# A change to a kernel

A Trainium2 kernel in raw Bass. Each change is traced through the code before it is run; then its result is given, and at the end why.

## The inputs

From the reference program:

~~~python
D_MODEL = 1024
BATCH = 1
SEQ = 256
DEPTH = 2
HEAD_DIM = 64
ROPE_THETA = 500000.0
ROPE_FRAC = 4
EPS = 1e-6
Q_BLOCK = 128
A_WIDTH = D_MODEL // 2
A_GROUPS = 4
A_GDIM = A_WIDTH // A_GROUPS
A_CHUNK = 128
B_HEADS = 8
B_QK_DIM = 32
B_V_DIM = 2 * B_QK_DIM
B_WIDTH = B_HEADS * B_V_DIM
C_WIDTH = D_MODEL // 2
C_KERNEL = 31
D_HEADS = 8
D_KV_GROUPS = 2
D_WIDTH = D_HEADS * HEAD_DIM
CMP_BLOCK = 32
CMP_STRIDE = 16
CMP_HIDDEN = 2 * HEAD_DIM
SLC_BLOCK = 64
SLC_TOPK = 16
WINDOW = 512
MEM_TOKENS = 256
M_HEADS = 4
M_WIDTH = M_HEADS * HEAD_DIM
MIX_WIDTH = A_WIDTH + B_WIDTH + M_WIDTH
EVEN_SPLITS = (A_WIDTH, A_WIDTH, A_WIDTH,
               2 * B_HEADS * B_QK_DIM, 2 * B_HEADS * B_QK_DIM, B_WIDTH, B_WIDTH,
               M_WIDTH, M_WIDTH)
ODD_SPLITS = (C_WIDTH, C_WIDTH, C_WIDTH,
              D_WIDTH, 6 * D_KV_GROUPS * HEAD_DIM, 3 * D_HEADS, D_WIDTH,
              M_WIDTH, M_WIDTH)
EVEN_IN = sum(EVEN_SPLITS)
ODD_IN = sum(ODD_SPLITS)
DEPTH_2 = 1
def setup_inputs(seed=0):
    out = dict(first_inputs(seed))
    for name, value in second_inputs(seed + 1).items():
        if name != "x":
            out[name + "_2"] = value
    return out
def setup_inputs(seed=0):
    import zlib
    import numpy as np
    out = dict(_drawn_inputs(seed))
    spreads = {}
    factors = {'mem_norm': 8.0,
     'l0_a_vnorm': 5.371,
     'l0_b_qnorm': 3.176,
     'l0_b_knorm': 3.023,
     'l0_b_lk1': 3.407,
     'l0_b_lq2': 200.0,
     'l0_b_subln': 3.843,
     'l0_m_qnorm': 8.0,
     'l0_m_knorm': 8.0,
     'l1_c_conv_b': 4.896,
     'l1_c_norm': 3.642,
     'l1_d_qnorm': 8.0,
     'l1_d_knorm': 8.0,
     'l1_d_cmp_pos_k': 21.539,
     'l1_d_cmp_pos_v': 31.072,
     'l1_m_qnorm': 8.0,
     'l1_m_knorm': 8.0,
     'norm1_w_2': 4.024,
     'merge_gate_b_2': 8.0,
     'ret_gn_w_2': 21.809,
     'lru_conv_b_2': 20.762,
     'lru_b_r_2': 49.715,
     'lru_b_i_2': 41.483,
     'norm2_w_2': 13.13,
     'ffn_conv_b_2': 19.313,
     'norm_f_w_2': 22.813}
    for name, (base, spread) in spreads.items():
        noise = np.random.default_rng([zlib.crc32(name.encode()), seed]).standard_normal(out[name].shape)
        drawn = base * np.exp(spread * noise) if base else spread * noise
        out[name] = __import__('jax').numpy.asarray(drawn.astype(out[name].dtype))
    for name, factor in factors.items():
        out[name] = (out[name] * factor).astype(out[name].dtype)
    return out
~~~

## The kernel

This version passes the check below. Parts that the changes do not touch are left out, as marked.

~~~python
from contextlib import ExitStack
from itertools import chain
import numpy as np
import concourse.bass as bass
from concourse import mybir
F32 = mybir.dt.float32
F32R = mybir.dt.float32r
I32 = mybir.dt.int32
ALU = mybir.AluOpType
ACT = mybir.ActivationFunctionType
AX_X = mybir.AxisListType.X
P = 128
S = 256
T = S // P
D = 1024
KT = D // P
CH = 512
HC = CH // 2
HALF = KT * HC
QUARTER = HALF // 2
# ... lines 21 to 27 stand in the diff
GELU_C = 0.7978845608028654
GELU_A = 0.044715
# ... lines 30 to 36 left out
EARLY = [("ident", P), ("causal", 3 * P), ("tril_t", P), ("cos0", 2 * 4), ("sin0", 2 * 4),
         ("mem_norm", KT), ("l0_norm", KT), ("a_vnorm", 512), ("a_bs", 4), ("a_ws_t", 512),
# ... lines 39 to 52 left out
def both_of(names):
    return [(n, h) for n in names for h in range(2)]
L0_FILL = ["a_v", "a_u", "a_g", "b_g"]
FILL = [both_of(L0_FILL), both_of(["c_g", "d_g"])]
FILL_UNITS = [20, 28]
CONV_END = 5
TURN_AT = {6: 0, 9: 1}
# ... lines 60 to 82 stand in the diff
        self.index = {n: i for i, n in enumerate(names)}
        self.after = {}
# ... lines 85 to 87 left out
    def claim(self, eng, name):
        turn = self.index[name] // len(self.full)
        if turn > 0:
            eng.wait_ge(self.free[self.slot(name)], turn)
    def arrived(self, eng, name):
        eng.wait_ge(self.full[self.slot(name)], self.index[name] // len(self.full) + 1)
    def read(self, eng, name):
        eng.wait_ge(self.free[self.slot(name)], self.index[name] // len(self.full) + 1)
# ... lines 96 to 100 left out
class Milestones:
    def __init__(self, sem, names):
        self.sem, self.names, self.done = sem, names, 0
    def mark(self, ins, name, eng):
        assert self.names[self.done] == name, (self.names[self.done], name)
        self.done += 1
        ins.then_inc(self.sem, 1)
        eng.wait_ge(self.sem, self.done)
    def wait(self, eng, name):
        eng.wait_ge(self.sem, self.names.index(name) + 1)
class Chain:
    def __init__(self, eng, sem):
        self.eng, self.sem, self.count = eng, sem, 0
    def __call__(self, ins):
        self.count += 1
        ins.then_inc(self.sem, 1)
        self.eng.wait_ge(self.sem, self.count)
# ... lines 118 to 134 left out
UNITS0 = [Unit("mem", h) for h in range(4)] + [Unit("diff", h, m) for h in range(8) for m in range(2)]
# ... lines 136 to 141 left out
    before = fill_after(i - 1, layer) // KT if i else 0
# ... lines 143 to 169 left out
def build(nc, early_d, late_d, positions_d, x_d, mem_d, blocks_d, out_d):
    e_at, e_width = offsets(EARLY)
    l_at, l_width = offsets(LATE)
    half_index = {h: i for i, h in enumerate(HALVES)}
    whole_index = {h: i for i, h in enumerate(WHOLE)}
    late_index = {h: i for i, h in enumerate(LATE_WHOLE)}
    half_done, whole_done, late_done = {}, {}, {}
    with ExitStack() as ctx:
        def sb(name, shape, dt=F32):
            return ctx.enter_context(nc.sbuf_tensor(name, shape, dt))
        def sem(name):
            return ctx.enter_context(nc.semaphore(name))
        x = sb("x", [P, T, D])
# ... lines 183 to 192 stand in the diff
        with ExitStack() as block_2:
            w_late = block_2.enter_context(nc.sbuf_tensor("w_late", [P, LATE_WHOLE_SLOTS, HALF], F32))
        y_t = (sb("y_hi", [P, KT, S], F32R), sb("y_lo", [P, KT, S], F32R))
        raw = sb("raw", [P, RAW_SLOTS, QUARTER])
# ... lines 197 to 199 left out
        mk_t = attention[:, 2048:3072].rearrange("p (l a s) -> p l a s", l=2, a=2)
        mq_t = attention[:, 3072:3584].rearrange("p (a s) -> p a s", a=2)
        late = attention[:, 0:l_width]
        positions = sb("positions", [P, T], I32)
        cos2 = sb("cos2", [P, T * 64])
        sin2 = sb("sin2", [P, T * 64])
# ... lines 206 to 209 left out
        q_t = sb("q_t", [P, 4, S])
        k_t = sb("k_t", [P, 4, S])
        logits = sb("logits", [P, 3, 512])
        gate_tmp = logits[:, 2, :].rearrange("p (t n) -> p t n", t=T)
# ... lines 214 to 243 left out
        def E(name, rows_=P):
            at, width = e_at[name]
            return early[0:rows_, at:at + width]
# ... lines 247 to 257 left out
        ident = E("ident")
        ws_masked = E("a_ws_t")
# ... lines 260 to 270 stand in the diff
        src_lo = Milestones(sem("src_lo"), [f"ffn{j}" for j in range(2 * FFN_STEPS)])
        src_hi = Milestones(sem("src_hi"), SRC)
# ... lines 273 to 275 left out
        n_units = len(UNITS0) + len(UNITS1)
        score = Ring([sem(f"score_full{i}") for i in range(3)], [sem(f"score_free{i}") for i in range(3)],
                     list(range(len(UNITS0))) + [("out0", 2), ("out0", 3)] + list(range(len(UNITS0), n_units))
# ... lines 279 to 282 left out
        normed = Milestones(sem("normed"), ["mem", "x0", "mk0", "q", "k", "mq0", "a_v", "y_m0", "y_a0", "y_b",
# ... lines 284 to 288 left out
        mean_ready = Milestones(sem("mean_ready"), [n for n, _ in NORMS])
        rstd_ready = Milestones(sem("rstd_ready"), [n for n, _ in NORMS])
# ... lines 291 to 293 left out
        gate_m = Milestones(sem("gate_m"), [0, 1])
# ... lines 295 to 299 left out
        x_ready = Milestones(sem("x_ready"), ["x1"] + [f"x{l}_{c}" for l in (2, 3) for c in range(4)] + ["final0", "final1"])
# ... lines 301 to 304 left out
        sin_args, sin_ready = sem("sin_args"), sem("sin_ready")
# ... lines 306 to 313 left out
        conv_gate, conv_gelu = sem("conv_gate"), sem("conv_gelu")
        down_done = sem("down_done")
# ... lines 316 to 348 stand in the diff
            for name in names:
                xpose.read(eng, name)
        def chunk_read(eng, name):
            for half in range(2):
                proj.read(eng, (name, half))
        norm_level = {}
        pv_after = {}
        def conv_tap(f, tap):
            return E("conv_w")[:, 31 * f + tap:31 * f + tap + 1], conv_in[f][:, tap:tap + S], conv_out[:, f, :]
        block_ = ctx.enter_context(nc.Block())
        @block_.tensor
        def _(pe):
            begun, begun_whole, begun_late = [0], [0], [0]
            def begin(half):
# ... lines 363 to 368 left out
                else:
                    assert half_index[half] == begun[0]
                    begun[0] += 1
                wait_half(pe, half)
            def ends(half, sem_, value):
                if half in whole_index:
                    whole_done[whole_index[half]] = (sem_, value)
                elif half in late_index:
                    late_done[late_index[half]] = (sem_, value)
# ... lines 378 to 384 stand in the diff
            def full_value(ring, name):
# ... lines 386 to 392 left out
            def pick(pair, *at):
                return [part[at] for part in pair]
            def rows_piece(name, half, src, cols=HC):
                proj.claim(pe, (name, half))
                begin((name, half))
                w = half_view((name, half))
                for t in range(T):
                    for k in range(KT):
                        mm = products(psum[:, PROJ_BANK + proj.slot((name, half)), t * HC:t * HC + cols],
                                      src(k, t) if callable(src) else pick(src, slice(None), k, slice(t * P, (t + 1) * P)),
                                      pick(w, slice(None), k, slice(0, cols)), k == 0, k == KT - 1)
                        if t == T - 1 and k == KT - 1:
                            fill(proj, mm, (name, half))
                            ends((name, half), *full_value(proj, (name, half)))
                        if k % 2 == 1:
                            yield
# ... lines 409 to 423 left out
            def project(name, src, cols=(HC, HC)):
                for half in range(2):
                    for _ in rows_piece(name, half, src, cols[half]):
                        pass
# ... lines 428 to 524 left out
            project("kv0", mem_t)
            normed.wait(pe, "x0")
# ... lines 527 to 544 stand in the diff
            turned(pe, "q0", "q1", "mk0")
            chunk_read(pe, "b_v")
            chunk_read(pe, "kv0")
            def operands0(u):
                if u.kind == "mem":
                    r, j = 64 * (u.head % 2), u.head // 2
                    return (mq_t[r:r + 64, j, :], mk_t[r:r + 64, 0, j, :],
                            lambda kb: mkv[:, 0, kb, 256 + 64 * u.head:320 + 64 * u.head])
                r, j = 32 * ((2 * u.head + u.sub) % 4), u.head // 2
                return (q_t[r:r + 32, j, :], k_t[r:r + 32, j, :],
                        lambda kb: rows[:, kb, 2560 + 64 * u.head:2624 + 64 * u.head])
            def layer_units(layer, units, base, operands, filler, ahead=lambda i: None):
                n, issued = len(units), 0
                pair_scores(base, units[0:2], operands)
                for i in range(n + 2):
                    while issued < fill_after(i, layer):
                        next(filler, None)
                        issued += 1
                    if 1 <= i <= n:
                        ahead(i - 1)
                        unit_turn(base + i - 1, units[i - 1])
                    if i % 2 == 1 and i + 1 < n:
                        pair_scores(base + i + 1, units[i + 1:i + 3], operands)
                    if i >= 2:
# ... lines 569 to 575 stand in the diff
                xpose.claim(pe, f"z{t}")
# ... lines 577 to 811 left out
            for i in range(FFN_STEPS):
                project_features(f"up_g{i}", h_t)
                project_features(f"up_v{i}", h_t)
# ... lines 815 to 818 left out
        def _(sp):
            for t in range(T):
                if t > 0:
                    sp.wait_ge(loaded["mem"], 16)
                sp.dma_start(rows[:, t, 0:D], mem_d[t * P:(t + 1) * P, :]).then_inc(loaded["mem"], 16)
# ... lines 824 to 838 stand in the diff
                                 ).then_inc(late_landed[j % LATE_WHOLE_SLOTS], 16)
# ... lines 840 to 851 stand in the diff
            sp.wait_ge(stored, 16 * T)
        @block_.scalar
        def _(act):
            link = Chain(act, act_chain)
            split = [0]
            def split_to(n):
                while split[0] < min(n, len(HALVES)):
# ... lines 859 to 866 stand in the diff
                                             ACT.Copy).then_inc(w_hi_ready, 1)
                    split[0] += 1
            def arrive(ring, name):
                split_to(ring.after[name] + LEAD)
                ring.arrived(act, name)
            def settle(ring, name):
                split_to(ring.after[name] + LEAD)
# ... lines 874 to 878 left out
            def source_hi(name, dst, gain):
# ... lines 880 to 883 left out
                else:
                    for a in range(2):
                        ins = nc.scalar.activation(dst[:, a, :], bank[:, a * S:(a + 1) * S], ACT.Copy,
                                                   scale=gain[:, a:a + 1])
                src_hi.mark(ins, name, act)
            def source(name, dst, gain):
                arrive(xpose, name)
                bank = psum[:, XPOSE_BANK + xpose.slot(name), :]
                if isinstance(gain, float):
                    ins = nc.scalar.activation(dst, bank.rearrange("p (a s) -> p a s", a=2), ACT.Copy, scale=gain)
                else:
                    for a in range(2):
                        ins = nc.scalar.activation(dst[:, a, :], bank[:, a * S:(a + 1) * S], ACT.Copy,
                                                   scale=gain[:, a:a + 1])
                xpose.freed(ins, name, act)
            def even_sources(names, dst, gain):
                for j in (0, 2):
                    source(f"{names}{j}", dst[:, 2 * j:2 * j + 2, :], gain[:, 2 * j:2 * j + 2])
            def sources_hi(names, dst, gain):
                for j in range(4):
                    source_hi(f"{names}{j}", dst[0][:, 2 * j:2 * j + 2, :], gain[:, 2 * j:2 * j + 2])
# ... lines 905 to 916 left out
            def part_squares(name, c):
                x_ready.wait(act, f"{name}_{c}")
# ... lines 919 to 925 left out
            def copy_chunk(name, dst, cols=(HC, HC)):
                for half in range(2):
                    arrive(proj, (name, half))
                    c = slice(half * HC, half * HC + cols[half])
                    proj.freed(nc.scalar.activation(
                        dst[:, :, c], bank_of((name, half)).rearrange("p (t n) -> p t n", t=T)[:, :, 0:cols[half]],
                        ACT.Copy), (name, half), act)
# ... lines 933 to 941 left out
            def unit_evac(i, u):
                arrive(xpose, ("unit", i))
                if i >= 2:
                    split_to(pv_after[i - 2] + LEAD)
# ... lines 946 to 951 left out
            act.wait_ge(loaded["early"], 16)
# ... lines 953 to 960 stand in the diff
            copy_chunk("b_q", rows[:, :, 1536:2048])
# ... lines 962 to 975 stand in the diff
                if p >= 2:
                    settle(proj, FILL[layer][p - 2])
# ... lines 978 to 980 left out
                else:
                    fill_act.mark(nc.scalar.activation(act_tmp[:, p_tmp, :], src, ACT.Tanh, scale=0.5),
# ... lines 983 to 987 left out
            def layer_units(layer, units, base, extra=lambda i: None):
                n = len(units)
                for i in range(n + 2):
                    if i < n:
                        unit_exp(base + i, units[i])
                        for p in pieces_at(i, layer):
                            gelu = layer == 0 and p < 4
                            fill_half(layer, p, FILL[layer][p], gelu)
                            if gelu:
                                fill_tanh(layer, p)
                    if 1 <= i <= n:
                        unit_evac(base + i - 1, units[i - 1])
                    extra(i)
            layer_units(0, UNITS0, 0)
# ... lines 1002 to 1007 stand in the diff
            even_sources("x1_", h_whole[0], E("l1_norm"))
            for half in range(2):
                arrive(proj, ("c_b", half))
                proj.freed(nc.scalar.activation(rows[:, half, 3584:4096], bank_of(("c_b", half)), ACT.Tanh, scale=0.5),
                           ("c_b", half), act)
            source("mk1", mk_t[:, 1], 1.0)
            copy_chunk("d_q", rows[:, :, 0:512])
            copy_chunk("dkv1", rows[:, :, 512:1024])
            for j in range(2):
                source(f"dq{j}", q_t[:, 2 * j:2 * j + 2, :], -64 ** -0.5)
            copy_chunk("m_qg1", rows[:, :, 1536:2048])
            gate_m.mark(nc.scalar.activation(gate_tmp[:, :, :], rows[:, :, 1792:2048], ACT.Tanh, scale=0.5), 1, act)
            for j in range(2):
                source(f"dk{j}", k_t[:, 2 * j:2 * j + 2, :], 1.0)
            for j, name in enumerate("kv"):
                arrive(xpose, f"hid_{name}")
                hid_tanh.mark(nc.scalar.activation(act_tmp[0:2 * N_CMP, j, 0:P],
                                                   psum[0:2 * N_CMP, XPOSE_BANK + xpose.slot(f"hid_{name}"), 0:P],
                                                   ACT.Tanh, scale=0.5), name, act)
            copy_chunk("dkv2", rows[:, :, 1024:1304], (HC, 24))
            nc.scalar.activation(gates[:, :, :], rows[:, :, 1280:1304], ACT.Tanh, scale=0.5).then_inc(gates_tanh, 1)
            act.wait_ge(gates_tanh, 1)
# ... lines 1030 to 1035 stand in the diff
                    act.wait_ge(yc_tanh, 1)
            layer_units(1, UNITS1, len(UNITS0), gate_conv)
            source("ya1_0", y_whole[0][:, 0:2, :], 0.25)
            source("ym1", h_whole[0][:, 0:2, :], 0.5)
            act.dma_start(late, late_d).then_inc(loaded["late"], 16)
# ... lines 1041 to 1049 stand in the diff
                for half in halves:
                    arrive(proj, (name, half))
# ... lines 1052 to 1054 left out
            copy_features("x_lru0", 3072, 0)
            copy_features("x_lru1", 3072, 2)
            copy_chunk("r_q", rows[:, :, 0:512])
            copy_chunk("r_k", rows[:, :, 512:1024])
            copy_features("y_lru0", 2048, 0, ACT.Gelu_apprx_tanh)
# ... lines 1060 to 1066 left out
            for b in range(4):
# ... lines 1068 to 1078 left out
                for j in range(2):
                    f = 2 * b + j
                    link(nc.scalar.activation(tile_of(0, f), tile_of(3072, f), ACT.Exp,
                                              scale=decay_coef[:, 1, f:f + 1], bias=decay_coef[:, 1, f:f + 1]))
                    ins = nc.scalar.activation(tile_of(3072, f), tile_of(3072, f), ACT.Tanh,
                                               scale=decay_coef[:, 0, f:f + 1], bias=decay_coef[:, 0, f:f + 1])
# ... lines 1085 to 1091 left out
            nc.scalar.activation(rows[:, :, 3072:4096], rows[:, :, 3072:4096], ACT.Sqrt, scale=0.25).then_inc(lru_root, 1)
# ... lines 1093 to 1096 left out
            def gate_tanh(b, half):
# ... lines 1098 to 1102 left out
                nc.scalar.activation(act_tmp[:, n % 2, :], bank_of(use), ACT.Tanh, scale=0.5).then_inc(g_tanh, 1)
# ... lines 1104 to 1118 left out
            for name in MIX_ORDER[0:4]:
# ... lines 1120 to 1123 left out
                for half in range(2):
                    use = (name, half)
                    arrive(proj, use)
                    for a in range(2):
                        f = 4 * b + 2 * half + a
                        ins = nc.scalar.activation(
                            tile_of((1024, 2048)[c], f), bank_of(use)[:, a * S:(a + 1) * S], ACT.Tanh,
                            scale=0.5, bias=half_bias[:, (2 + c) * KT + f:(2 + c) * KT + f + 1])
# ... lines 1132 to 1138 left out
            for i in range(FFN_STEPS):
                for half in range(2):
                    split_to(proj.after[(f"up_g{i}", half)] + LEAD)
                    act.wait_ge(conv_gate, 2 * i + half + 1)
                    part = rows[:, i % 2, 512 * half:512 * (half + 1)]
                    nc.scalar.activation(part, part, ACT.Gelu_apprx_tanh).then_inc(conv_gelu, 1)
# ... lines 1145 to 1156 left out
        def _(vec):
            link = Chain(vec, vec_chain)
            V = nc.vector
            split = [0]
            def split_to(n):
                split[0] = max(split[0], min(n, len(HALVES)))
# ... lines 1163 to 1184 left out
            def source(name, dst, gain):
                arrive(xpose, name)
                bank = psum[:, XPOSE_BANK + xpose.slot(name), :]
                if isinstance(gain, float):
                    ins = V.tensor_scalar(dst, bank.rearrange("p (a s) -> p a s", a=2), gain, None, ALU.mult)
                else:
                    for a in range(2):
                        ins = V.tensor_scalar(dst[:, a, :], bank[:, a * S:(a + 1) * S], gain[:, a:a + 1], None, ALU.mult)
                xpose.freed(ins, name, vec)
            def odd_sources(names, dst, gain):
                for j in (1, 3):
                    source(f"{names}{j}", dst[:, 2 * j:2 * j + 2, :], gain[:, 2 * j:2 * j + 2])
            def sources_lo(names, pair, gain):
                for j in range(4):
                    source_lo(f"{names}{j}", pair, 2 * j, gain[:, 2 * j:2 * j + 2])
# ... lines 1200 to 1205 stand in the diff
                n = mean_ready.names.index(name)
                norm_level[name] = split[0]
                mean_ready.mark(V.tensor_scalar(mean_sq[0:sums.shape[0], n % 2, 0:NORMS[n][1]], sums,
                                                factor * factor / count, EPS, ALU.mult, ALU.add), name, vec)
# ... lines 1210 to 1213 left out
            def scale_from(name, sums, count, factor=1.0, between=None):
# ... lines 1215 to 1224 stand in the diff
            def group_squares(src):
                p, a, g, d = src.shape
# ... lines 1227 to 1270 left out
            def turn_in(name, dst, factor=None):
                arrive(xpose, name)
                src = psum[:, XPOSE_BANK + xpose.slot(name), :].rearrange("p (a s) -> p a s", a=2)
                if factor is None:
                    ins = V.tensor_copy(dst, src)
                else:
                    ins = V.tensor_scalar(dst, src, factor, None, ALU.mult)
                xpose.freed(ins, name, vec)
# ... lines 1279 to 1292 left out
            link(V.memset(lam_tmp[:, :], 0.0))
            norm_rows("mem", rows, rows)
# ... lines 1295 to 1301 stand in the diff
            for j, (a, b) in enumerate((("b_lq1", "b_lk1"), ("b_lq2", "b_lk2"))):
                link(V.tensor_tensor(scratch[:, 0:32], E(a), E(b), ALU.mult))
# ... lines 1304 to 1323 left out
            def recurrence_rate():
# ... lines 1325 to 1328 left out
                V.tensor_copy(lam_exp_in[:, :], scratch[:, 4 * KT:5 * KT]).then_inc(lam_neg, 1)
# ... lines 1330 to 1341 left out
                link(V.scalar_tensor_tensor(acc, acc, 2.0, scratch[:, 5 * KT:6 * KT], ALU.mult, ALU.add))
# ... lines 1343 to 1345 left out
            def angles():
                vec.wait_ge(loaded["positions"], 16)
                pos_f, ang, turns = rope_tmp[:, 0, 0:T], rope_tmp[:, 1, :], rope_tmp[:, 2, :]
# ... lines 1349 to 1364 stand in the diff
                chunk_settled(f"kv{l}")
                normed.mark(grouped_norm(f"mk{l}", heads(mkv[:, l], 0, 4, 64), E(f"m{l}_knorm")), f"mk{l}", vec)
            memory_keys(0)
            vec.wait_ge(lam_exp, 1)
# ... lines 1369 to 1388 stand in the diff
                if u.kind == "cmp":
                    link(V.tensor_tensor(bank[:, 0:u.width], bank[:, 0:u.width], E("cmp_mask"), ALU.add))
                elif u.causal:
                    corners = [v.rearrange("p (b k) -> p b k", k=P)[:, 0:3:2, :] for v in (bank[:, 0:3 * P], E("causal"))]
# ... lines 1393 to 1401 left out
            def unit_out(i, u, dst, factor, first):
# ... lines 1403 to 1409 left out
                part = dst[:, :, 64 * u.head:64 * (u.head + 1)]
# ... lines 1411 to 1426 left out
            def layer_units(layer, units, base, place, piece, extra):
                n = len(units)
                for i in range(n + 3):
                    if i < n:
                        unit_max(base + i, units[i])
                    if i >= 3:
                        unit_out(base + i - 3, units[i - 3], *place(units[i - 3]))
                    if i < n:
                        for p in pieces_at(i, layer):
                            piece(p)
                    extra(i)
            FILL0_COL = {"a_v": 512, "a_u": 0, "a_g": 1024, "b_g": 3072}
            def piece0(p):
                name, t = L0_FILL[p // 2], p % 2
# ... lines 1441 to 1444 left out
            def place0(u):
# ... lines 1446 to 1452 stand in the diff
                    if AV_NORM_AT[i] == 3:
                        normed.mark(ins, "a_v", vec)
            layer_units(0, UNITS0, 0, place0, piece0, extra0)
# ... lines 1456 to 1473 left out
            def residual(layer):
                for c in range(4):
# ... lines 1476 to 1478 left out
                    part = x[:, :, c * HC:(c + 1) * HC]
# ... lines 1480 to 1528 left out
            gate_m.wait(vec, 1)
# ... lines 1530 to 1601 left out
            layer_units(1, UNITS1, len(UNITS0), place1, piece1, extra1)
            normed.mark(V.tensor_tensor(rows[:, :, 2560:3072], rows[:, :, 2560:3072], rows[:, :, 3072:3584], ALU.mult),
                        "y_d", vec)
            source("ya1_1", y_whole[0][:, 2:4, :], 0.25)
# ... lines 1606 to 1614 stand in the diff
            link(V.tensor_scalar(half_bias[:, 2 * KT:], L("merge_b"), 0.5, None, ALU.mult))
# ... lines 1616 to 1632 left out
            vec.wait_ge(sin_ready, 1)
# ... lines 1634 to 1707 left out
            for name, c0 in (("lru_o", 2048), ("ret_o", 1024)):
                for b in range(2):
                    for half in range(2):
# ... lines 1711 to 1713 left out
                        part = pair_of(c0, i)
# ... lines 1715 to 1717 left out
            for b in range(2):
                for half in range(2):
                    use = (f"mix_out{b}", half)
                    arrive(proj, use)
                    part = x[:, :, b * CH + half * HC:b * CH + (half + 1) * HC]
# ... lines 1723 to 1727 left out
            for i in range(FFN_STEPS):
# ... lines 1729 to 1747 left out
                for half in range(2):
# ... lines 1749 to 1758 left out
                    k = 4 * (i % 2) + 2 * half
# ... lines 1760 to 1769 stand in the diff
                    part = x[:, t, half * CH:(half + 1) * CH]
                    ins = V.tensor_tensor(part, psum[:, 4 + 2 * t + half, :], part, ALU.add)
# ... lines 1772 to 1778 left out
        def _(pool):
# ... lines 1780 to 1797 stand in the diff
                mean_ready.wait(pool, name)
# ... lines 1799 to 1913 left out
~~~

## The check

Each version is built for the chip and then run in the instruction-level simulator with its race detector on. The run must end, and the outputs must be finite and agree with the reference within bounds. A version can fail by a data race, a semaphore race, a deadlock, NaN or inf, wrong values, a read of memory that it has not written, or a refusal by the build. The simulator fills memory that was never written with NaN and refuses most reads of bytes that still belong to an earlier tile.

## Change 1, to the kernel above

~~~diff
--- before.py
+++ after.py
@@ -21,7 +21,6 @@
 LO_COLS = 256
 RAW_SLOTS = 4
 SPLIT_SLOTS = 3
-WHOLE_SLOTS = 2 * SPLIT_SLOTS - 1
 LEAD = 2
 EPS = 1e-6
 FAR = 1e30
@@ -60,23 +59,34 @@
 AV_NORM_AT = {7: 0, 8: 1, 10: 2, 11: 3}
 YC_NORM_AT = {11: 0, 12: 1, 13: 2, 14: 3}
 YC_GATE = 16
+LOW_BESIDE_NORM = {"q": both_of(["m_qg0"]), "k": [("b_v", 1)]}
 BESIDE_NORM = {"dq": 3, "dk": 2, "mq1": 3, "kc": 4}
 CONV_IN = [(n, half) for half in range(2) for n in ("c_b", "c_a")]
 MIX_ORDER = ["gate_r0", "gate_r1", "gate_l0", "gate_l1", "lru_o0", "lru_o1", "ret_o0", "ret_o1"]
 def out_halves(layer):
     return [(f"out{layer}_r", 0)] + [(f"out{layer}", c) for c in range(4)]
-WHOLE = (both_of(["kv0", "b_q", "b_k", "m_qg0", "b_v"] + L0_FILL) + out_halves(0)
+L0_SPLIT = both_of(["b_q", "b_k", "m_qg0", "b_v"] + L0_FILL)
+WHOLE = (both_of(["kv0"]) + out_halves(0)
          + both_of(["kv1"]) + CONV_IN + both_of(["d_q", "dkv1", "m_qg1", "cmp_w1", "dkv2", "c_g", "d_g"]) + out_halves(1))
-HALVES = (both_of(["x_lru0", "x_lru1", "r_q", "r_k", "y_lru0", "y_lru1", "r_v0", "r_v1", "g_ret0", "g_ret1"]
+HALVES = (L0_SPLIT + both_of(["x_lru0", "x_lru1", "r_q", "r_k", "y_lru0", "y_lru1", "r_v0", "r_v1", "g_ret0", "g_ret1"]
                  + MIX_ORDER[0:4] + ["ret_o0", "ret_o1"])
           + both_of([f"{n}{i}" for i in range(FFN_STEPS) for n in ("up_g", "up_v")][0:2])
           + [h for i in range(1, FFN_STEPS) for h in both_of([f"up_g{i}", f"up_v{i}", f"down{i - 1}"])]
           + both_of([f"down{FFN_STEPS - 1}"]))
+MEM_BLOCK = 8
+WHOLE_RING = [9, 4, 5, 6, 7]
+WHOLE_BLOCK = [9, 0] + [WHOLE_RING[j % len(WHOLE_RING)] for j in range(len(WHOLE) - 2)]
+WHOLE_TURN = [WHOLE_BLOCK[:j].count(b) for j, b in enumerate(WHOLE_BLOCK)]
+def split_slot(j):
+    return (j + 2) % SPLIT_SLOTS
+def whole_ahead(j):
+    return max([i for i in range(j) if WHOLE_BLOCK[i] == WHOLE_BLOCK[j]], default=None)
 LATE_WHOLE = both_of(["lru_w", "lru_o0", "lru_o1", "mix_out0", "mix_out1"])
 LATE_WHOLE_SLOTS = 2
 BESIDE_LRU = [("y_lru1", 1), ("r_v0", 0), ("r_v0", 1), ("r_v1", 0)]
 LATE_BESIDE = {("r_q", 0): (0, 1), ("g_ret1", 0): (2, 3), ("ret_o0", 1): (4,), ("ret_o1", 0): (5,), ("ret_o1", 1): (6, 7),
                ("up_g0", 1): (8, 9)}
+VECTOR_LO = [("b_k", 1), ("m_qg0", 0), ("m_qg0", 1), ("b_v", 1), HALVES[-1]]
 class Ring:
     def __init__(self, full, free, names):
         self.full, self.free, self.names = full, free, names
@@ -183,10 +193,8 @@
         h_rows = sb("h_rows", [P, T, D])
         rows = sb("rows", [P, T, 4096])
         with ExitStack() as first_layers:
-            h_whole, y_whole = ([first_layers.enter_context(nc.sbuf_tensor(n, [P, KT, S], F32))]
-                                for n in ("h_whole", "y_whole"))
-            mem_t = [first_layers.enter_context(nc.sbuf_tensor("mem_t", [P, KT, S], F32))]
-            w_whole = first_layers.enter_context(nc.sbuf_tensor("w_whole", [P, WHOLE_SLOTS, HALF], F32))
+            first = first_layers.enter_context(nc.sbuf_tensor("first", [P, 10, HALF], F32))
+            h_whole, y_whole, mem_t = ([first[:, b, :].rearrange("p (k s) -> p k s", k=KT)] for b in (0, 1, MEM_BLOCK))
         h_t = (sb("h_hi", [P, KT, S], F32R), sb("h_lo", [P, KT, S], F32R))
         w_parts = [sb(f"w_{n}{i}", [P, HALF], F32R) for i in range(SPLIT_SLOTS) for n in ("hi", "lo")]
         w_hi, w_lo = w_parts[0::2], w_parts[1::2]
@@ -260,11 +268,11 @@
         loaded = {n: sem(f"{n}_loaded") for n in ("early", "mem", "x", "positions", "late")}
         quarter_landed = [sem(f"quarter_landed{i}") for i in range(RAW_SLOTS)]
         late_landed = [sem(f"late_landed{i}") for i in range(LATE_WHOLE_SLOTS)]
-        whole_landed = [sem(f"whole_landed{i}") for i in range(WHOLE_SLOTS)]
+        whole_landed = {b: sem(f"whole_landed{b}") for b in sorted(set(WHOLE_BLOCK))}
         w_hi_ready = sem("w_hi_ready")
         w_lo_ready = sem("w_lo_ready")
-        w_lo_last = sem("w_lo_last")
-        SRC = ([f"x2_{j}" for j in range(4)] + [f"ret_y{j}" for j in range(4)]
+        w_lo_vector = sem("w_lo_vector")
+        SRC = ([f"x0_{j}" for j in range(4)] + [f"x2_{j}" for j in range(4)] + [f"ret_y{j}" for j in range(4)]
                + [f"x3_{j}" for j in range(4)] + [f"ffn{j}" for j in range(2 * FFN_STEPS)])
         src_full = Milestones(sem("src_full"), ["cmp", "xc", "lru_y"] + [f"mix{i}" for i in range(4)]
                               + [f"ffn{j}" for j in range(2 * FFN_STEPS)])
@@ -316,33 +324,36 @@
         out_ready = sem("out_ready")
         vec_chain, act_chain, pool_chain = sem("vec_chain"), sem("act_chain"), sem("pool_chain")
         stored = sem("stored")
+        def low_parts(q):
+            mine = HALVES[q // 2] in VECTOR_LO
+            ahead = sum((h in VECTOR_LO) == mine for h in HALVES[:q // 2])
+            return (w_lo_vector if mine else w_lo_ready), 2 * ahead + q % 2 + 1
         def wait_half(eng, half):
             if half in whole_index:
-                turn, i = divmod(whole_index[half], WHOLE_SLOTS)
-                eng.wait_ge(whole_landed[i], 32 * (turn + 1))
+                j = whole_index[half]
+                eng.wait_ge(whole_landed[WHOLE_BLOCK[j]], 32 * (WHOLE_TURN[j] + 1))
             elif half in late_index:
                 turn, i = divmod(late_index[half], LATE_WHOLE_SLOTS)
                 eng.wait_ge(late_landed[i], 32 * (turn + 1))
-            elif half == HALVES[-1]:
-                eng.wait_ge(w_lo_last, 2)
             else:
-                eng.wait_ge(w_lo_ready, 2 * (half_index[half] + 1))
+                eng.wait_ge(*low_parts(2 * half_index[half] + 1))
         def split_part(w, q):
-            return w[q // 2 % SPLIT_SLOTS][:, q % 2 * QUARTER:(q % 2 + 1) * QUARTER]
+            return w[split_slot(q // 2)][:, q % 2 * QUARTER:(q % 2 + 1) * QUARTER]
         def half_view(half, cols=HC):
             if half in whole_index:
-                parts = [w_whole[:, whole_index[half] % WHOLE_SLOTS, :]]
+                parts = [first[:, WHOLE_BLOCK[whole_index[half]], :]]
             elif half in late_index:
                 parts = [w_late[:, late_index[half] % LATE_WHOLE_SLOTS, :]]
             else:
-                parts = [w[half_index[half] % SPLIT_SLOTS][:, :] for w in (w_hi, w_lo)]
+                parts = [w[split_slot(half_index[half])][:, :] for w in (w_hi, w_lo)]
             return [w.rearrange("p (k n) -> p k n", n=cols) for w in parts]
-        def slot_left(eng, part):
-            if part > 0:
-                last = max(j for j in whole_done if j % WHOLE_SLOTS == part - 1)
-                eng.wait_ge(*whole_done[last])
-            else:
-                eng.wait_ge(*whole_done[whole_index[("kv1", 1)]])
+        def block_left(eng, block):
+            eng.wait_ge(*whole_done[max(j for j, b in enumerate(WHOLE_BLOCK) if b == block)])
+        def slot_left(eng, j, part):
+            if len(L0_SPLIT) <= j < len(L0_SPLIT) + SPLIT_SLOTS:
+                block = 2 + 2 * split_slot(j) + part
+                if block in WHOLE_RING:
+                    block_left(eng, block)
         def out_ring(c):
             return (proj, PROJ_BANK) if c < 2 else (score, SCORE_BANK)
         def turned(eng, *names):
@@ -378,7 +389,9 @@
                 else:
                     half_done[half_index[half]] = (sem_, value)
             def level():
-                return begun[0] if begun[0] else -LEAD
+                if begun[0] <= len(L0_SPLIT):
+                    return min(begun[0], len(L0_SPLIT) - LEAD) if begun[0] else -LEAD
+                return begun[0]
             def fill(ring, mm, name):
                 ring.filled(mm, name)
                 ring.after[name] = level()
@@ -527,18 +540,18 @@
             for j in range(4):
                 turn_pair(f"x0_{j}", lambda a, t: h_rows[:, t, (2 * j + a) * P:(2 * j + a + 1) * P])
             turned(pe, "x0_2", "x0_3")
-            project("b_q", h_whole)
+            project("b_q", h_t)
             normed.wait(pe, "mk0")
             turn_pair("mk0", lambda a, t: mkv[:, 0, t, a * P:(a + 1) * P])
-            project("b_k", h_whole)
+            project("b_k", h_t)
+            project("m_qg0", h_t)
             normed.wait(pe, "q")
             for j in range(2):
                 turn_pair(f"q{j}", lambda a, t: rows[:, t, 1536 + (2 * j + a) * P:1536 + (2 * j + a + 1) * P])
-            project("m_qg0", h_whole)
+            project("b_v", h_t)
             normed.wait(pe, "k")
             for j in range(2):
                 turn_pair(f"k{j}", lambda a, t: rows[:, t, 2048 + (2 * j + a) * P:2048 + (2 * j + a + 1) * P])
-            project("b_v", h_whole)
             normed.wait(pe, "mq0")
             turn_pair("mq0", lambda a, t: rows[:, t, 3584 + a * P:3584 + (a + 1) * P])
             turned(pe, "k0", "k1", "mq0")
@@ -569,7 +582,7 @@
                         unit_values(base + i - 2, units[i - 2], operands(units[i - 2])[2])
                 for _ in filler:
                     pass
-            layer_units(0, UNITS0, 0, operands0, (s for name, half in FILL[0] for s in rows_piece(name, half, h_whole)))
+            layer_units(0, UNITS0, 0, operands0, (s for name, half in FILL[0] for s in rows_piece(name, half, h_t)))
             pe.wait_ge(ws_ready, 1)
             normed.wait(pe, "a_v")
             for t in range(T):
@@ -824,15 +837,25 @@
             sp.dma_start(early[:, :], early_d).then_inc(loaded["early"], 16)
             sp.dma_start(x[:, :, :], x_d.rearrange("(t p) d -> p t d", p=P)).then_inc(loaded["x"], 16)
             sp.dma_start(positions[:, :], positions_d).then_inc(loaded["positions"], 16)
-            for j in range(len(WHOLE)):
-                if j >= WHOLE_SLOTS:
-                    sp.wait_ge(*whole_done[j - WHOLE_SLOTS])
+            def load_whole(j):
+                ahead, block = whole_ahead(j), WHOLE_BLOCK[j]
+                if ahead is not None:
+                    sp.wait_ge(*whole_done[ahead])
+                elif 2 <= block < MEM_BLOCK:
+                    last = max(i for i in range(len(L0_SPLIT)) if split_slot(i) == (block - 2) // 2)
+                    sp.wait_ge(*half_done[last])
                 for n in range(2):
-                    sp.dma_start(w_whole[:, j % WHOLE_SLOTS, n * QUARTER:(n + 1) * QUARTER],
-                                 blocks_d[2 * j + n]).then_inc(whole_landed[j % WHOLE_SLOTS], 16)
+                    sp.dma_start(first[:, block, n * QUARTER:(n + 1) * QUARTER],
+                                 blocks_d[2 * j + n]).then_inc(whole_landed[block], 16)
+            for j in range(2):
+                load_whole(j)
             def load_late(j):
                 if j >= LATE_WHOLE_SLOTS:
                     sp.wait_ge(*late_done[j - LATE_WHOLE_SLOTS])
+                elif j == 0:
+                    sp.wait_ge(*whole_done[whole_index[("kv1", 1)]])
+                else:
+                    block_left(sp, 9)
                 for n in range(2):
                     sp.dma_start(w_late[:, j % LATE_WHOLE_SLOTS, n * QUARTER:(n + 1) * QUARTER],
                                  blocks_d[2 * (len(WHOLE) + len(HALVES) + j) + n]
@@ -840,12 +863,18 @@
             late_at = {half_index[h]: js for h, js in LATE_BESIDE.items()}
             for q in range(2 * len(HALVES)):
                 if q >= RAW_SLOTS:
-                    sp.wait_ge(w_lo_ready, q - RAW_SLOTS + 1)
+                    sp.wait_ge(*low_parts(q - RAW_SLOTS))
                 sp.dma_start(raw[:, q % RAW_SLOTS, :],
                              blocks_d[2 * len(WHOLE) + q]).then_inc(quarter_landed[q % RAW_SLOTS], 16)
                 if q % 2 == 1:
                     for j in late_at.get(q // 2, ()):
                         load_late(j)
+                if q == 2 * len(L0_SPLIT) - 1:
+                    for j in range(2, whole_index[("out1_r", 0)]):
+                        load_whole(j)
+                if q == 2 * len(L0_SPLIT) + RAW_SLOTS - 1:
+                    for j in range(whole_index[("out1_r", 0)], len(WHOLE)):
+                        load_whole(j)
             for t in range(T):
                 sp.wait_ge(out_ready, t + 1)
                 sp.dma_start(out_d[t * P:(t + 1) * P, :], h_rows[:, t, :]).then_inc(stored, 16)
@@ -859,8 +888,7 @@
                     j = split[0]
                     if j >= SPLIT_SLOTS:
                         act.wait_ge(*half_done[j - SPLIT_SLOTS])
-                    else:
-                        slot_left(act, 2 * j)
+                    slot_left(act, j, 0)
                     for q in (2 * j, 2 * j + 1):
                         act.wait_ge(quarter_landed[q % RAW_SLOTS], 16 * (q // RAW_SLOTS + 1))
                         nc.scalar.activation(split_part(w_hi, q), raw[:, q % RAW_SLOTS, :],
@@ -953,8 +981,10 @@
             even_sources("mem", mem_t[0], E("mem_norm"))
             act.wait_ge(loaded["x"], 16)
             square_sums("x0", x)
+            split_to(2)
             copy_chunk("kv0", mkv[:, 0])
-            even_sources("x0_", h_whole[0], E("l0_norm"))
+            sources_hi("x0_", h_t, E("l0_norm"))
+            split_to(SPLIT_SLOTS)
             act.wait_ge(lam_dots, 1)
             nc.scalar.activation(lam_tmp[:, 2:4], lam_tmp[:, 0:2], ACT.Exp).then_inc(lam_exp, 1)
             act.wait_ge(lam_exp, 1)
@@ -962,14 +992,16 @@
             act.wait_ge(lam_neg, 1)
             nc.scalar.activation(lam_exp_in[:, :], lam_exp_in[:, :], ACT.Exp).then_inc(lam_neg_exp, 1)
             act.wait_ge(lam_neg_exp, 1)
+            source("mk0", mk_t[:, 0], 1.0)
             copy_chunk("b_k", rows[:, :, 2048:2560])
             copy_chunk("m_qg0", rows[:, :, 3584:4096])
             gate_m.mark(nc.scalar.activation(gate_tmp[:, :, :], rows[:, :, 3840:4096], ACT.Tanh, scale=0.5), 0, act)
-            act.wait_ge(sin_args, 1)
-            link(nc.scalar.activation(cos2[:, :], cos2[:, :], ACT.Sin))
-            nc.scalar.activation(sin2[:, :], sin2[:, :], ACT.Sin).then_inc(sin_ready, 1)
-            act.wait_ge(sin_ready, 1)
+            for j in range(2):
+                source(f"q{j}", q_t[:, 2 * j:2 * j + 2, :], -32 ** -0.5)
             copy_chunk("b_v", rows[:, :, 2560:3072])
+            for j in range(2):
+                source(f"k{j}", k_t[:, 2 * j:2 * j + 2, :], 1.0)
+            source("mq0", mq_t[:, :, :], -64 ** -0.5)
             def fill_half(layer, p, name, gelu):
                 arrive(proj, name)
                 p_tmp = (p + layer) % 2
@@ -1002,6 +1034,10 @@
             source("ym0", h_whole[0][:, 0:2, :], 0.5)
             source("ya0_0", y_whole[0][:, 0:2, :], 0.25)
             source("yb0_0", y_whole[0][:, 4:6, :], 0.5 * (1.0 - LAM_INIT))
+            act.wait_ge(sin_args, 1)
+            link(nc.scalar.activation(cos2[:, :], cos2[:, :], ACT.Sin))
+            nc.scalar.activation(sin2[:, :], sin2[:, :], ACT.Sin).then_inc(sin_ready, 1)
+            act.wait_ge(sin_ready, 1)
             x_ready.wait(act, "x1")
             square_sums("x1", x)
             copy_chunk("kv1", mkv[:, 1])
@@ -1030,6 +1066,8 @@
             settle(xpose, "hid_k")
             settle(xpose, "hid_v")
             def gate_conv(i):
+                if i == 20:
+                    split_to(len(L0_SPLIT) + 1)
                 if i == YC_GATE:
                     act.wait_ge(yc_normed, 1)
                     nc.scalar.activation(yc_gate, rows[:, :, 3584:4096], ACT.Tanh, scale=0.5).then_inc(yc_tanh, 1)
@@ -1041,9 +1079,9 @@
             source("yb1_0", y_whole[0][:, 4:6, :], 0.5)
             for c in range(3):
                 part_squares("x2", c)
-            split_to(LEAD)
+            split_to(len(L0_SPLIT) + LEAD)
             part_squares("x2", 3)
-            split_to(SPLIT_SLOTS)
+            split_to(len(L0_SPLIT) + SPLIT_SLOTS)
             act.wait_ge(loaded["late"], 16)
             sources_hi("x2_", h_t, L("norm1"))
             def copy_features(name, c0, i0, func=ACT.Copy, halves=(0, 1)):
@@ -1200,6 +1238,11 @@
             def lower(name, pair, at, src):
                 src_hi.wait(vec, name)
                 src_lo.mark(V.tensor_tensor(pair[1][at], src, pair[0][at].bitcast(F32), ALU.subtract), name, vec)
+            def own_low_parts(half):
+                for q in (2 * half_index[half], 2 * half_index[half] + 1):
+                    vec.wait_ge(w_hi_ready, q + 1)
+                    V.tensor_tensor(split_part(w_lo, q), raw[:, q % RAW_SLOTS, :], split_part(w_hi, q).bitcast(F32),
+                                    ALU.subtract).then_inc(w_lo_vector, 1)
             def spread(ap, shape, axis):
                 return ap.unsqueeze(axis).broadcast_to(shape)
             def mean_from(name, sums, count, factor):
@@ -1215,10 +1258,10 @@
                 mean_from(name, sums, count, factor)
                 if name in BESIDE_NORM:
                     taps(BESIDE_NORM[name])
-                elif name == "q":
+                for half in LOW_BESIDE_NORM.get(name, ()):
+                    own_low_parts(half)
+                if name == "k":
                     recurrence_rate()
-                elif name == "k":
-                    angles()
                 if between is not None:
                     between()
                 return root_of(name, sums.shape[0])
@@ -1295,7 +1338,8 @@
             vec.wait_ge(loaded["early"], 16)
             odd_sources("mem", mem_t[0], E("mem_norm"))
             norm_rows("x0", x, h_rows)
-            odd_sources("x0_", h_whole[0], E("l0_norm"))
+            split_to(2)
+            sources_lo("x0_", h_t, E("l0_norm"))
             ws = [ws_masked.rearrange("p (g t) -> p g t", g=4)] * 2
             V.tensor_tensor(ws[0], ws[1], spread(E("tril_t"), [P, 4, P], 1), ALU.mult).then_inc(ws_ready, 1)
             vec.wait_ge(ws_ready, 1)
@@ -1349,16 +1393,20 @@
                 link(V.tensor_copy(pos_f, positions[:, :]))
                 for t in range(T):
                     link(V.tensor_scalar(ang[:, t * 64:(t + 1) * 64], E("inv_freq"), pos_f[:, t:t + 1], None, ALU.mult))
+                yield
                 for shift, dst in ((0.25, cos2), (0.0, sin2)):
                     link(V.tensor_scalar(turns, ang, float(1 / (2 * np.pi)), shift, ALU.mult, ALU.add))
                     link(V.tensor_scalar(turns, turns, ROUND, ROUND, ALU.add, ALU.subtract))
+                    yield
                     link(V.scalar_tensor_tensor(dst[:, :], turns, -TWO_PI_PARTS[0], ang, ALU.mult, ALU.add))
                     for part in TWO_PI_PARTS[1:]:
                         link(V.scalar_tensor_tensor(dst[:, :], turns, -part, dst[:, :], ALU.mult, ALU.add))
+                        yield
                     link(V.tensor_scalar(dst[:, :], dst[:, :], 2 * np.pi * shift, PI_BELOW, ALU.add, ALU.min))
                     ins = V.tensor_scalar(dst[:, :], dst[:, :], -PI_BELOW, None, ALU.max)
                     if shift:
                         link(ins)
+                    yield
                 ins.then_inc(sin_args, 1)
                 vec.wait_ge(sin_args, 1)
             def memory_keys(l):
@@ -1369,20 +1417,18 @@
             link(V.tensor_tensor(lam_tmp[:, 4:5], lam_tmp[:, 3:4], lam_tmp[:, 2:3], ALU.subtract))
             for t in range(T):
                 link(V.tensor_scalar(coef[:, t:t + 1], lam_tmp[:, 4:5], LAM_INIT, None, ALU.subtract))
-            turn_in("mk0", mk_t[:, 0])
+            own_low_parts(("b_k", 1))
             for j, (name, c0, gain, dst) in enumerate((("q", 1536, "b_qnorm", q_t), ("k", 2048, "b_knorm", k_t))):
                 chunk_settled("b_" + name)
+                split_to(3 if name == "q" else 7)
                 v = heads(rows, c0, 16, 32)
                 link(grouped_norm(name, v, E(gain)))
                 normed.mark(rope(v, E("cos0"), E("sin0"), 4), name, vec)
-                for j in range(2):
-                    turn_in(f"{name}{j}", dst[:, 2 * j:2 * j + 2, :], -32 ** -0.5 if name == "q" else None)
             chunk_settled("m_qg0")
             normed.mark(grouped_norm("mq0", heads(rows, 3584, 4, 64), E("m0_qnorm")), "mq0", vec)
             gate_m.wait(vec, 0)
             link(V.scalar_tensor_tensor(rows[:, :, 3840:4096], gate_tmp[:, :, :], 1.0, rows[:, :, 3840:4096],
                                         ALU.add, ALU.mult))
-            turn_in("mq0", mq_t[:, :, :], -64 ** -0.5)
             def unit_max(i, u):
                 arrive(score, i)
                 bank = psum[:, SCORE_BANK + score.slot(i), :]
@@ -1446,7 +1492,11 @@
                 if u.kind == "mem":
                     return rows[:, :, 3584:3840], None, True
                 return rows[:, :, 1536:2048], coef[:, :] if u.sub == 1 else None, u.sub == 0
+            angle_steps = angles()
             def extra0(i):
+                if i >= 12:
+                    for _ in range(3):
+                        next(angle_steps, None)
                 if i in AV_NORM_AT:
                     ins = norm_step(AV_NORM_AT[i], "a_v", heads(rows, 512, 4, P),
                                     E("a_vnorm").rearrange("p (g d) -> p g d", d=P), 0.5)
@@ -1606,9 +1656,9 @@
             source("yb1_1", y_whole[0][:, 6:8, :], 0.5)
             residual(1)
             vec.wait_ge(loaded["late"], 16)
-            split_to(1)
+            split_to(len(L0_SPLIT) + 1)
             norm_diag("x2")
-            split_to(LEAD)
+            split_to(len(L0_SPLIT) + LEAD)
             sources_lo("x2_", h_t, L("norm1"))
             for n, name in enumerate(("lru_b_r", "lru_b_i")):
                 link(V.tensor_scalar(half_bias[:, n * KT:(n + 1) * KT], L(name), 0.5, None, ALU.mult))
@@ -1760,10 +1810,7 @@
                     lower(name, y_t, (slice(None), slice(k, k + 2), slice(None)),
                           hidden.rearrange("p (k s) -> p k s", k=2))
             split_to(len(HALVES))
-            for q in (2 * len(HALVES) - 2, 2 * len(HALVES) - 1):
-                vec.wait_ge(w_hi_ready, q + 1)
-                V.tensor_tensor(split_part(w_lo, q), raw[:, q % RAW_SLOTS, :], split_part(w_hi, q).bitcast(F32),
-                                ALU.subtract).then_inc(w_lo_last, 1)
+            own_low_parts(HALVES[-1])
             for t in range(T):
                 vec.wait_ge(down_done, 2 * FFN_STEPS - 1 + t)
                 for half in range(2):
@@ -1780,18 +1827,19 @@
             link = Chain(pool, pool_chain)
             split = [0]
             def split_to(n):
-                while split[0] < min(n, len(HALVES) - 1):
+                while split[0] < min(n, len(HALVES)):
                     j = split[0]
+                    split[0] += 1
+                    if HALVES[j] in VECTOR_LO:
+                        continue
                     for q in (2 * j, 2 * j + 1):
                         pool.wait_ge(w_hi_ready, q + 1)
-                        if j < SPLIT_SLOTS:
-                            slot_left(pool, 2 * j + 1)
+                        slot_left(pool, j, 1)
                         lo, full, hi = split_part(w_lo, q), raw[:, q % RAW_SLOTS, :], split_part(w_hi, q)
                         for c in range(0, QUARTER, LO_COLS):
                             at = slice(c, c + LO_COLS)
                             ins = nc.gpsimd.tensor_tensor(lo[:, at], full[:, at], hi[:, at].bitcast(F32), ALU.subtract)
                         ins.then_inc(w_lo_ready, 1)
-                    split[0] += 1
             link(nc.gpsimd.memset(minus_half[:, :], -0.5))
             for n, (name, width) in enumerate(NORMS):
                 split_to(norm_level[name])
~~~

### Trace

1. Hunks in order.
- Constants: `WHOLE_SLOTS` goes; `LOW_BESIDE_NORM`, `L0_SPLIT` (16 halves), `WHOLE_RING`, `WHOLE_BLOCK`, `WHOLE_TURN`, `split_slot`, `whole_ahead`, `VECTOR_LO` come. Sixteen layer-0 halves move from WHOLE to the front of HALVES.
- Memory: `h_whole`, `y_whole`, `mem_t`, `w_whole` become one `first` of 10 blocks of HALF.
- Semaphores: `whole_landed` per block; `w_lo_last` becomes `w_lo_vector`; SRC gains `x0_*`.
- Helpers: `low_parts`, `wait_half`, `split_part`, `half_view`, `block_left`, `slot_left`, `level`.
- PE: layer-0 projections read `h_t`; `b_v` and `m_qg0` move.
- SP: `load_whole` is interleaved with the quarter loads.
- ACT: `split_to` calls, q/k/mq0/mk0 sources, Sin moved.
- Vector: `own_low_parts`, `angles` as a generator, `turn_in` calls removed.
- Pool: skips VECTOR_LO halves.

2. Space. HALF = 8*256 = 2048 floats = 8192 bytes. Before: h_whole, y_whole and mem_t are 3 blocks (KT*S = 2048 floats), w_whole 5 slots, together 8. After: 10 blocks, 81920 bytes. `first_layers` is closed before `h_t`, `w_parts`, `w_late` and `y_t` are allocated, so those lie over it: h_hi block 0, h_lo block 1, w_hi0 2, w_lo0 3, w_hi1 4, w_lo1 5, w_hi2 6, w_lo2 7, w_late 8 and 9. `w_late` has 2 slots and `block_2` closes, so y_hi, y_lo lie over blocks 8 and 9 as well. Before, the same overlay reached 10 blocks, so the peak does not grow.

3. Counts. WHOLE: kv0 2, out_halves(0) 5, kv1 2, CONV_IN 4, d_q..d_g 14 (seven names), out_halves(1) 5: 32 in all. WHOLE_BLOCK = [9, 0, then 9,4,5,6,7 repeated]. Index 2 is block 9, turn 1 (`count` of 9 before it is 1); index 3 is block 4; index 7 is block 9, turn 2. `wait_half` asks 32*(turn+1), in step with two DMAs per turn.

4. Block 0 for kv0 half 1 holds w while `h_hi` lies at block 0. Question: who orders ACT's `sources_hi("x0_", h_t, ...)` after PE's reading of ("kv0",1)? ACT runs `copy_chunk("kv0", mkv[:, 0])` first, whose `arrive(proj, ("kv0", 1))` waits for the full increment of the last matmul. PE matmuls complete in program order, so block 0 is released. h_lo in block 1: unused by WHOLE; `y_whole` is later. Closed. mem_t is block 8, used by kv0 and later kv1.

5. Split slots. split_slot(0) = 2 (blocks 6,7), split_slot(1) = 0 (2,3), split_slot(2) = 1 (4,5). Sixteen L0 halves: j=15 gives 17%3 = 2, j=14 gives 1, j=13 gives 0. Block 4 and 5 belong to slot 1, last half 14; 6, 7 to slot 2, last half 15. `load_whole` for first use waits `half_done[last]` with the same formula: (4-2)//2 = 1, (6-2)//2 = 2. PE's last reader precedes. Then the later halves 16, 17, 18: split_slot 0, 1, 2. `slot_left` fires for 16≤j<19: j=16 blocks 2, 3, not in the ring, no wait; j=17 blocks 4 and 5; j=18 blocks 6 and 7, each waiting the last `whole_done` of its block. ACT's `act.wait_ge(*half_done[j-3])` also stands. Pool's lo write of half 16 rests on w_hi_ready, which follows ACT's wait on half_done[13].

6. h_t at layer 0 lies over h_whole, y_whole. `h_whole[0][:, 0:2, :]` is written by `source("ym0", ...)` after the fill pieces are read from h_t; `ym0` goes through xpose filled on PE after the `for _ in filler: pass`, so PE has finished `rows_piece(..., h_t)`. The y_whole writes take the same route; h_lo is read only in those products. Closed by PE completion order.

7. Milestones of SRC: `src_hi.mark` asserts x0_0..3 first; `src_lo` names `[f"ffn{j}"...]` do not contain x0, and `sources_lo` calls `source_lo`, whose body is left out; x2_ already takes that path. Its name list is unchanged for `x2_`, so `x0_` can go the same way, through SRC and xpose freeing. PE's `turned(pe, "x0_2", "x0_3")` waits xpose.read for slots; with source_lo doing the freeing as in x2, the four names are freed in order on Vector, so the earlier names are covered.

8. SP order. Two whole loads, then q = 0..31. At q ≥ 4: `sp.wait_ge(*low_parts(q-4))`. VECTOR_LO halves: L0_SPLIT indices b_q 0,1; b_k 2,3; m_qg0 4,5; b_v 6,7; so vector owns 3, 4, 5, 7 and the last. low_parts(6) (half 3): ahead 0, value 1 on w_lo_vector. low_parts(16) (half 8): pool's ahead is 0,1,2,6 = 4, value 9. The raw slot of q-4 is freed only when its lo part is made; ACT's hi read precedes that through w_hi_ready. Sound.

9. Semaphore race on w_lo_vector: own_low_parts order on Vector is b_k1 (3), m_qg0 (4, 5) inside norm q, b_v1 (7) inside norm k, then last. Order matches. Each increments from Vector alone. Consecutive subtractions complete in FIFO order.

10. Deadlock walk. ACT's `split_to(2)` makes halves 0,1 before kv0's copy; blocks 6,7,2,3 overlay nothing live (kv0 in 9 and 0). `split_to(3)` after sources makes half 2 in blocks 4,5. Half 3 needs half_done[0], PE's b_q half 0, which needs only src x0 and half 0. `copy_chunk("b_q")` arrives with after+LEAD: level in begin of b_q0 = 1, so split_to(3); b_q1 gives 4, needing half_done[0] and quarters 6, 7, which wait low_parts(2), (3), Pool half 1. Vector's half 3 low comes after `memory_keys(0)` and `lam_exp`, both ahead on ACT: lam_exp is after split_to(3), before `copy_chunk("b_q")`. kv0 copied earlier. No cycle.

11. b_k: `copy_chunk("b_k")` second half: level 4, split_to(6): half 5 needs half_done[2] and quarters 10, 11, needing low_parts(6), (7), Vector half 3, already issued before norm q. b_k half 0: split_to(5). `source("mk0", ...)` comes first on ACT; PE turns mk0 after b_q, before b_k. Its after is level()=2, giving split 4. m_qg0 copies: halves to 7, 8. Half 6 needs quarters 12, 13, which need low_parts(8), (9), Vector half 4 beside norm q. Norm q waits `chunk_settled("b_q")`, then `mean_ready`, Pool and root. Pool's `split_to(norm_level["q"])` must not need more than is ready: Vector `split_to(3)` sets split[0]=3 unless raised already; halves 0..2 on Pool. Half 5's low on Vector in norm q waits w_hi_ready 12: ACT makes half 5 in b_k half 1's arrive, needing half_done[2]: PE's b_k half 0, which needs half 2 lo and proj slots. PE's order is b_q, mk0, b_k, m_qg0, then `normed.wait(pe, "q")`, so b_k0 is not behind q. Closed.

12. m_qg0 needs proj.claim slots freed by ACT's copies of b_q, b_k, and low halves 4, 5 from Vector. Norm k: `split_to(7)`; chunk_settled("b_k"); Pool half 6 needs w_hi_ready 14, made at m_qg0 half 0's arrive (level 5, split 7), needing half_done[3]. Half 7: split at m_qg0 half 1 arrive, split 8, needs quarters 14, 15 → low_parts(10), (11), Vector half 5: done in norm q; half_done[4]: PE's m_qg0 half 0. Vector's b_v1 low waits w_hi_ready 16: before ACT reaches `source q`, so free. Pool's norm k is at most 7 halves. Closed.

13. ACT then waits on `q0`: PE after normed q and m_qg0. Vector's normed q precedes k. `b_v` then copied before `k0`. PE's b_v begins after the q turns; b_v half 1 needs Vector's low half 7, inside norm k. `copy_chunk("b_v")` level 7 and 8: splits 9, 10; quarters 16 to 19 need low 12 to 15. Half 9 needs half_done[6]. PE's k turn comes after b_v. Closed. xpose claims: q0, q1 freed by ACT before k0, k1.

14. Ring names for xpose and proj are in left-out lines; is the new PE order matched? Project order b_q, b_k, m_qg0, b_v is unchanged among proj names; xpose order x0, mk0, q, k, mq0 is unchanged. Freed semaphore moves from Vector to ACT, per slot: uses of one slot are ordered by claim, so increments stay ordered.

15. rows hazard: Vector writes rope into 1536..2560, PE transposes after normed. Vector's m_qg0 norm writes rows 3584..3840 after chunk_settled; ACT's copies wrote them. Gate writes 3840..4096 from gate_m. Removed turn_in: `q_t`, `k_t`, `mq_t`, `mk_t` lie in attention or own buffers; PE waits `turned(...)` "q0","q1","mk0","k0","k1","mq0". Does the `dst` loop variable stay unused? Harmless.

16. angles: steps. Yields: after ang 1; per shift 1+ (after each turn), each part, end. With TWO_PI_PARTS of about 3: 1+2*(1+2+1) = 9 yields. extra0 at i = 12..22 (n = 20, n+3 = 23) makes 33 next calls: exhausted, increments `sin_args`. Its scratch `rope_tmp` is shared with rope, which at layer 0 is finished; PV and norm_step may use other scratch. ACT's Sin comes after ym0/ya0/yb0 sources, and sin_args is issued before Vector reaches those. Vector's `sin_ready` wait is later. A last `ins` at shift 0 yields before then_inc; the increment is placed on the earlier instruction object on resume, still attached to it.

17. link skip: at shift 0 the final `ins` is not chained, but `vec.wait_ge(sin_args, 1)` follows at the next resume. Between, `extra0` yields and other instructions run, none touching sin2.

18. level(): after L0, begun=16 stays: min(16, 14) = 14, so +LEAD gives 16; no early split of half 16. At begun 15, 14 too. gate_conv(20) does `split_to(17)`: half 16 into blocks 2,3, needing quarters 32, 33. SP reaches q=32 after `load_whole` for j = 2..26 (index of out1_r), i.e. through d_g: each waits whole_done of the ahead, or half_done at a block's first use. PE runs d_g inside layer-1 fill at FILL_UNITS[1]. Then q=32..35, then out1 loads. Quarters 32..35 need low_parts(28..31), done. Load of j=26 waits on whole_done[21]; no demand on split. Then j≥27 after q=35, which itself waits only on low of layer 0; the loads wait whole_done of the ahead. Good: out1 loads are not blocked by half 16.

19. Index of out1_r: 2+5+2+4+14 = 27. range(2,27). q=36 waits low_parts(32), half 16. ACT's split_to(17) at unit index 20 of UNITS1 blocks on quarters 32, 33, which need load 26: whole_done[21] (ring of five). 21 is the ninth of the 14 names, cmp_w1 or dkv2 region: index 13 d_q, 15 dkv1, 17 m_qg1, 19 cmp_w1, 21 dkv2, 23 c_g, 25 d_g. Done before units. Closed.

20. Late blocks: `load_late(0)` in slot 0 = block 8 = mem_t: waits kv1's last; slot 1 = block 9: `block_left(sp, 9)`. WHOLE_BLOCK==9 last: j-2 multiple of 5, j = 27 → 25; whole_done[27] is out1_r. j=0 occurs beside r_q, index 20; SP there is in program order after out1 loads. `late_at` keyed by half_index, shifted consistently. y_t over blocks 8, 9 comes later, unchanged from w_late.

21. Half 16 into blocks 2, 3: not ring. h_t write `x2_` over blocks 0, 1: sources after y1 residual; h_whole `ym1` and y_whole are read by out1, and x2 rests on the residual. Final split_to(19) of ACT after part_squares("x2",3) needs block_left of 6, and Pool's low part block_left of 7; out1 complete. split_to(18) comes before that, between c 2 and 3: blocks 4, 5; WHOLE index 31 is out1 c=3, (31-2)%5 = 4 → block 7; 30 → 6; 29 → 5; 28 → 4. Blocks 4, 5 hold out1 c=0, 1. Done earlier. Vector's `split_to(17)` before norm_diag("x2") has Pool wait half 16 only. Closed.

22. VECTOR_LO last half: low_parts(2*index): ahead 4, value 9 and 10. `HALVES[-1]` low by Vector after `split_to(len(HALVES))`; Pool skips it. SP has no q beyond. Values: four halves give 8, last 10. Consistent.

23. Precision. Layer 0's projections move from plain F32 products to split F32R products, hi plus lo; `rows_piece` calls `products` with two-part picks, as the later projections on `h_t` do. Here the matmul F32R inputs are written as F32R: hi is written by ACT into F32R tiles, lo by Vector and, for the weight halves outside VECTOR_LO, by Pool. `half_view` returns matched lengths. Host-side block packing in HALVES/WHOLE order is in left-out lines.

24. The weighing. No fault survives. The riskiest access is ACT's hi write of x0 over block 0 while kv0 half 1 may be in use, closed by `copy_chunk("kv0", mkv[:, 0])` ahead of `sources_hi("x0_", ...)`; for h_lo, block 1 has no WHOLE load. Residual risk lies in the unseen `source_lo`, scratch sharing of `angles`, and packing. The forecast is a pass.

Verdict before the run: it passes the check (chance of passing: 72 in 100).

### Result

The version deadlocked.

~~~text
DeadlockException: Deadlock detected!
simulate(): machine quiescent with 27 timeline(s) still parked — deadlock:
  core 0 I-337: parked on SemWait { wait: SyncWait { sync_type: semaphore, id: 125, ant_name: Some("proj_free0"), wait_mode: sem_ge_imm, wait_value: Some(3), wait_reg: None }, receive_overhead_ns: 12 }
  core 0 I-5789: parked on SemWait { wait: SyncWait { sync_type: semaphore, id: 119, ant_name: Some("w_lo_vector"), wait_mode: sem_ge_imm, wait_value: Some(3), wait_reg: None }, receive_overhead_ns: 0 }
  core 0 I-6296: parked on SemWait { wait: SyncWait { sync_type: semaphore, id: 161, ant_name: Some("lam_neg"), wait_mode: sem_ge_imm, wait_value: Some(1), wait_reg: None }, receive_overhead_ns: 8 }
  core 0 I-7661: parked on SemWait { wait: SyncWait { sync_type: semaphore, id: 117, ant_name: Some("w_hi_ready"), wait_mode: sem_ge_imm, wait_value: Some(9), wait_reg: None }, receive_overhead_ns: 7 }
[cut]
~~~

## Trying a fix

ACT and Vector wait on each other. ACT, past `copy_chunk("b_q", ...)`, is parked at `act.wait_ge(lam_neg, 1)`; only `recurrence_rate()` raises `lam_neg`, and the change moved that call from norm q to norm k. Vector is still in norm q: `own_low_parts(("m_qg0", 0))` is half 4, so its first wait is `w_hi_ready` 2*4+1 = 9. ACT makes half 4 only at `copy_chunk("b_k", ...)`, behind `lam_neg`. The rest follows: SP's `low_parts(8)` is `w_lo_vector` 3, and PE, likely claiming `m_qg0` half 0, wants `proj_free0` 3 from the `b_k` copy. A repair must raise `lam_neg` before Vector waits for half 4. Returning the call to norm q, ahead of the low parts, does so and keeps its earlier scratch window; behind them, the cycle would remain.

~~~diff
--- before.py
+++ after.py
@@ -1259,8 +1259,8 @@
                 if name in BESIDE_NORM:
                     taps(BESIDE_NORM[name])
+                if name == "q":
+                    recurrence_rate()
                 for half in LOW_BESIDE_NORM.get(name, ()):
                     own_low_parts(half)
-                if name == "k":
-                    recurrence_rate()
                 if between is not None:
                     between()
~~~

Vector raises `lam_neg` before its `w_hi_ready` wait of 9, so ACT can finish the Exp, copy `b_k` and make halves 4 and 5. No semaphore count or space total changes. Should `recurrence_rate()` wait for `lam_neg_exp`, ACT supplies it without needing either `m_qg0` low part. The remaining risk is a later fault that this stop hid: Pool's split levels during the layer-0 units, or the scratch of the spread-out `angles`. A pass is likelier than not. Chance of passing: 72 in 100.

The patched version passed the check.

The run confirms that raising `lam_neg` ahead of the low parts ends the deadlock, and that no second fault was hidden behind it in the simulator; the patched version was not run on a chip. It cures the fault and gives up only the later place of `recurrence_rate()`. The patch text's "must" is too strong, for ACT's `lam_neg` wait and Exp could be moved instead. With the call left in norm k they would have to go behind the `m_qg0` copy: behind the `b_k` copy alone, Vector's low parts of half 7 would wait for `w_hi_ready` 15 ahead of the call, and ACT makes half 7 only at `m_qg0` half 1. That "only" this call raises `lam_neg` holds for the printed lines.

## Why change 1 failed

The deciding rule comes from the code: a wait must not precede, on its engine, work that its increment needs. Before the change norm "q" called `recurrence_rate()` directly, with no low parts ahead of it, so ACT's wait was met. A chip would hang too, since engines meet only through semaphores; the Trainium skill's page on debugging hangs lists unsatisfiable waits as a cause.

The trace in hindsight. Step 11 is where the forecast failed: "`source("mk0", ...)` comes first on ACT" is true against the b_k copy, but it leaves out what stands ahead of that source. The diff's context lines put `act.wait_ge(lam_neg, 1)`, an Exp and `act.wait_ge(lam_neg_exp, 1)` between the b_q copy and that source. Step 10 ends at `copy_chunk("b_q")` and step 11 begins at b_k, so neither meets that wait; step 11 then ends at "Closed", and so does step 12, with ACT assumed free to go on splitting.

Step 1 lists the Vector hunk without the move of `recurrence_rate()` from "q" to "k", and no later step visits it.

Step 11 had even noted that ACT makes half 5 in "b_k half 1's arrive"; asking what stands before that copy would have shown the cycle. Step 24's forecast of a pass falls with it; the patched version bears out steps 9 and 10 on the order of the low parts and on halves 0 to 3.

To carry over. When a change moves a call that carries a `then_inc`, or puts new waits ahead of it, find the wait it feeds on the other engine and check that nothing behind that wait is needed to reach the increment. List an engine's unchanged waits in program order as well as the changed lines.
